# A change to a kernel

A Trainium2 kernel in raw Bass. Each change is traced through the code before it is run; then its result is given, and at the end why.

## The inputs

From the reference program:

~~~python
D_MODEL = 1024
BATCH = 1
SEQ = 512
DEPTH = 1
GRID_W = 64
HEAD_DIM = 64
N_HEADS_DIL = 8
N_HEADS_NA = 8
WIDTH_DIL = N_HEADS_DIL * HEAD_DIM
WIDTH_NA = N_HEADS_NA * HEAD_DIM
DIL_PATTERNS = ((128, 1), (512, 4), (2048, 16))
QUERY_BLOCK = 64
NA_ROWS_MAX = 8
NA_COLS = 16
T5_BUCKETS = 32
T5_MAX_DISTANCE = 1024
D_FF = 2816
CONV_WIDTH = 3
RMS_EPS = 1e-6
IN_SPLITS = (WIDTH_DIL, WIDTH_DIL, WIDTH_DIL, WIDTH_NA, WIDTH_NA, WIDTH_NA, D_MODEL, D_MODEL)
IN_COLS = sum(IN_SPLITS)
DEPTH_2 = 2
CTX_LEN = 256
N_BRANCH = 3
BRANCH_W = 1024
Q_BLOCK = 128
EPS = 1e-6
ROPE_BASE = 10000.0
NEG_INF = -1e30
MLA_HEADS = 8
MLA_NOPE = 64
MLA_ROPE = 32
MLA_V = 128
MLA_Q_RANK = 384
MLA_KV_RANK = 256
DIFF_HEADS = 8
DIFF_HD = 64
DIFF_V = 2 * DIFF_HD
SWA_HEADS = 16
SWA_KV_HEADS = 4
SWA_GROUP = SWA_HEADS // SWA_KV_HEADS
SWA_HD = 64
WINDOW = 128
D_IN = sum(IN_SPLITS_2)
_drawn_inputs = setup_inputs
def setup_inputs(seed=0):
    out = dict(first_inputs(seed))
    for name, value in second_inputs(seed + 1).items():
        if name != "x":
            out[name + "_2"] = value
    return out
def setup_inputs(seed=0):
    import zlib
    import numpy as np
    out = dict(_drawn_inputs(seed))
    spreads = {}
    factors = {'g_mix': 8.0,
     'g_ffn': 3.898,
     'conv_b': 8.0,
     'g_final': 2.714,
     'b_mod_2': 5.188,
     'norm_g_2': 5.635,
     'mla_q_norm_2': 8.0,
     'mla_kv_norm_2': 8.0,
     'diff_lq1_2': 2.911,
     'diff_lk1_2': 8.0,
     'diff_lk2_2': 6.283,
     'diff_subln_2': 8.0,
     'swa_sink_2': 8.0,
     'final_norm_2': 2.865}
    for name, (base, spread) in spreads.items():
        noise = np.random.default_rng([zlib.crc32(name.encode()), seed]).standard_normal(out[name].shape)
        drawn = base * np.exp(spread * noise) if base else spread * noise
        out[name] = __import__('jax').numpy.asarray(drawn.astype(out[name].dtype))
    for name, factor in factors.items():
        out[name] = (out[name] * factor).astype(out[name].dtype)
    return out
~~~

## The kernel

This version passes the check below. Parts that the changes do not touch are left out, as marked.

~~~python
import math
from itertools import islice
from contextlib import ExitStack
import numpy as np
import concourse.bass as bass
from concourse import mybir
F32 = mybir.dt.float32
F32R = mybir.dt.float32r
ACT = mybir.ActivationFunctionType
ALU = mybir.AluOpType
AXX = mybir.AxisListType.X
D = 1024
NK = D // 128
LAT = 512
CTX = 256
TOK = LAT + CTX
# ... lines 17 to 71 left out
class Stage:
# ... lines 73 to 78 left out
    def at(self, base):
        self.base = dict(base)
        return self
def plan():
# ... lines 83 to 88 left out
    for l in range(2):
        cq = l == 0
# ... lines 91 to 106 left out
        st += [Stage("out", name="layer", ctx=cq, l=l)]
    st += [Stage("norm", what="final", nk=8, size=D, ctx=False), Stage("store")]
    now = {}
    def add(s, **kw):
# ... lines 111 to 117 stand in the diff
    for i, s in enumerate(st):
        s.base = dict(now)
        s.index = i
        k = s.kind
        if k == "norm":
            add(s, square=s["nk"], square_mm=s["nk"], rstd=1)
            if s["what"] in ("h1", "h2", "layer"):
                add(s, scaled=8, high=8)
        elif k == "units":
            n, subs = s["n"], s["subs"]
# ... lines 128 to 134 stand in the diff
                add(s, q_mm=n, k_mm=n, kv_ev=n, v_ev=n, z_ev=n, tanh=n, rope_mm=n, roped=n)
            if s["name"] == "diff":
                add(s, vt_in=n, vt_mm=n, v_ev=n, z_ev=n, tanh=n, rope_mm=2 * n, roped=2 * n, o_sq=n, o_ss=n, o_rs=n)
            if s["name"] == "swa":
# ... lines 139 to 170 left out
def program(nc, w, out, scratch_t5, scratch_na):
    stages, totals = plan()
    ctx = ExitStack()
    with ctx:
        def sb(name, shape, dt=F32):
            return ctx.enter_context(nc.sbuf_tensor(name, shape, dt))
# ... lines 177 to 180 left out
        Y = YM[:, 0:NK * TOK].rearrange("p (k t) -> p k t", k=NK)
        M = YM[:, NK * TOK:2 * NK * TOK].rearrange("p (k t) -> p k t", k=NK)
        CT = YM[:, 0:NK * CTX].rearrange("p (k t) -> p k t", k=NK)
        F = YM[:, 0:NF * LAT].rearrange("p (k t) -> p k t", k=NF)
        WRAW = sb("w_raw", [128, 2, NK, 128])
        WR = sb("w_high", [128, 2, NK, 128], F32R)
        WL = sb("w_low", [128, 2, NK, 128], F32R)
# ... lines 188 to 193 stand in the diff
        PP = sb("probs", [128, 5120])
        PT = sb("probsT", [128, 2, LAT])
        VT = sb("vectors", [128, 356])
        ident = sb("ident", [128, 128])
# ... lines 198 to 200 left out
        IDR = sb("ident_r", [128, 128], F32R)
        MASK = {k: sb("mask_" + k, [128, 128], F32R) for k in ("before", "after")}
# ... lines 203 to 217 left out
        PS = ctx.enter_context(nc.psum_tensor("ps", [128, 4096], F32))
        def bank(b, n=512, lo=0):
            return PS[:, 512 * b + lo:512 * b + lo + n]
        SQ = PP[:, 0:2 * TOK].rearrange("p (s t) -> p s t", s=2)
        RS = PP[:, 2 * TOK:3 * TOK]
        TU = PP[:, 3 * TOK:5 * TOK].rearrange("p (s t) -> p s t", s=2)
        P4 = PP[:, 0:4 * TOK].rearrange("p (q t) -> p q t", q=4)
        PC = PP[:, 4 * TOK:4 * TOK + 2 * CTX].rearrange("p (q t) -> p q t", q=2)
# ... lines 226 to 236 left out
        def sem(name):
            return ctx.enter_context(nc.semaphore(name))
        S = {k: sem("s_" + k) for k in totals if k not in ("h", "n")}
# ... lines 240 to 268 left out
        def cnt(s, key, t, per, off):
            return t * per + (s.base[key] + off)
# ... lines 271 to 277 left out
        def load_split(sp, s, t, per, off, parts):
# ... lines 279 to 281 left out
            for dst, src in parts:
                sp.dma_start(WRAW[:, k, dst[0], dst[1]], src).then_inc(s_raw[k], 16)
        def cols(wv, c0, n=128, at=0):
            return [((slice(4 * a, 4 * a + 4), slice(at, at + n)), wv[:, 4 * a:4 * a + 4, bass.ds(c0, n)]) for a in (1, 0)]
        def load_plain(sp, s, t, per, off, parts):
# ... lines 287 to 289 left out
            for dst, src in parts:
                sp.dma_start(WN[:, k, dst[0]:dst[0] + dst[1]].rearrange("p (k m) -> p k m", k=dst[2]), src).then_inc(s_plain[k], 16)
# ... lines 292 to 294 left out
        def sp_setup(sp, s):
            x = w["x"][0].rearrange("(a p) d -> p a d", p=128)
            def rows(dst0, tile, src):
# ... lines 298 to 339 left out
        def sp_stage(sp, s):
# ... lines 341 to 345 left out
            elif k == "units":
                n, nh = s["n"], s["nh"]
                name = s["name"]
                if s["first"]:
                    c0 = 0 if name == "dil" else 1536
# ... lines 351 to 423 left out
        def act_high(act, s, t, per, off):
# ... lines 425 to 431 left out
            act.activation(WR[:, k], WRAW[:, k], ACT.Copy).then_inc(s_high, 1)
        def dve_low(dve, s, t, per, off):
# ... lines 434 to 438 left out
            nc.vector.tensor_tensor(WL[:, k], WRAW[:, k], WR[:, k].bitcast(F32), ALU.subtract).then_inc(s_low, 1)
        def mm(*a, **kw):
            return nc.tensor.matmul(*a, **kw)
# ... lines 442 to 458 left out
        def few(steps, n):
            for _ in range(n):
                next(steps, None)
        def mod_steps(pe, s, t, per, off, col, c):
            kk = plain_slot(s, t, per, off)
# ... lines 464 to 479 left out
        def tgroups(b, ctxq, m=128):
            g = [(0, LAT, PS[0:m, 512 * b:512 * b + 512])]
            if ctxq:
                g.append((LAT, CTX, PS[0:m, 512 * b + 512:512 * b + 768]))
# ... lines 484 to 541 stand in the diff
            name, cq = s["name"], s["cq"]
            res = []
            if s["first"]:
                for j in range(2):
# ... lines 546 to 557 left out
            for c in range(4):
                if name == "swa":
                    qts = [q for q in (c - 1, c, c + 1) if 0 <= q < 4]
                    tiles = []
                    for q in qts:
                        c0, c1 = max(q - 1, 0), min(q + 1, 3)
# ... lines 564 to 568 left out
                res.append((tiles, v(c), PS[r, 5 * 512 + 128 * qts[0]:5 * 512 + 128 * qts[-1] + 128], False, c == 3))
            if cq:
                for c in range(2):
                    res.append(([PC[:, qt, 128 * c:128 * c + 128] for qt in range(2)], v(4 + c), PS[r, 7 * 512:7 * 512 + 256], c == 0, c == 1))
# ... lines 573 to 600 stand in the diff
            n, per = s["items"], s["unroll"] * s["subs"] * s["items"]
            for idx, it in enumerate(items_of(s, i, sub)):
                o = (u * s["subs"] + sub) * n + idx
                for at, args in splits:
# ... lines 605 to 612 left out
                act.activation(it["dst"], src, ACT.Exp, bias=NM[:, idx:idx + 1], accum_out=SL[:, idx:idx + 1]).then_inc(S["exped"], 1)
        def dve_softmax(dve, s, t, u, i, sub, splits):
            n, per = s["items"], s["unroll"] * s["subs"] * s["items"]
            its = items_of(s, i, sub)
            v = nc.vector
            def maxima(idx):
                it, o = its[idx], (u * s["subs"] + sub) * n + idx
                dve.wait_ge(S["scores"], cnt(s, "scores", t, per, o + 1))
                b = 2048 + 1024 * (idx % 2)
                src = PS[:, b + it["lo"]:b + it["hi"]]
                if s["first"]:
                    v.tensor_tensor_reduce(out=it["dst"], in0=src, in1=it["bias"], scale=1.0, scalar=-3.0e38, op0=ALU.add, op1=ALU.max,
                                           accum_out=MX[:, idx:idx + 1])
                    v.drain()
                    v.tensor_scalar(NM[:, idx:idx + 1], MX[:, idx:idx + 1], -1.0, None, ALU.mult).then_inc(S["maxed"], 1)
                elif s["name"] == "swa":
                    h = 2 * i + sub
                    v.tensor_reduce(MX[:, idx:idx + 1], src, AXX, ALU.max, negate=True)
                    v.drain()
                    v.tensor_tensor(NM[:, idx:idx + 1], MX[:, idx:idx + 1], NSK[:, s["l"], h:h + 1], ALU.min).then_inc(S["maxed"], 1)
                else:
                    v.tensor_reduce(NM[:, idx:idx + 1], src, AXX, ALU.max, negate=True).then_inc(S["maxed"], 1)
            def normalise(idx):
                it, o = its[idx], (u * s["subs"] + sub) * n + idx
                dve.wait_ge(S["exped"], cnt(s, "exped", t, per, o + 1))
                one = slice(idx, idx + 1)
                if s["name"] == "swa":
                    v.tensor_tensor(SL[:, one], SL[:, one], SE[:, one], ALU.add)
                    v.drain()
                v.reciprocal(RL[:, one], SL[:, one])
                v.drain()
                if it["map"] == 0:
                    v.tensor_scalar(it["dst"], it["dst"], RL[:, one], None, ALU.mult).then_inc(S["normed"], 1)
                else:
                    v.tensor_scalar(RL[:, one], RL[:, one], NLAM[:, s["l"]:s["l"] + 1], None, ALU.mult)
                    v.drain()
                    v.scalar_tensor_tensor(out=it["acc"], in0=it["dst"], scalar=RL[:, one], in1=it["acc"], op0=ALU.mult,
                                           op1=ALU.add).then_inc(S["normed"], 1)
# ... lines 651 to 658 left out
        def pe_values(pe, s, t, u, i, sub, beside=lambda: None, side=iter(()), first=0, n_side=1):
# ... lines 660 to 667 left out
            def product(c):
# ... lines 669 to 672 left out
                if c == n - 1:
                    last.then_inc(S["o_done"], 1)
            pe.wait_ge(S["normed"], cnt(s, "normed", t, per * s["items"], (po + 1) * s["items"]))
            if s["name"] != "swa":
                pe.wait_ge(S["v_ev"], cnt(s, "v_ev", t, s["unroll"], u + 1))
# ... lines 678 to 686 left out
        def evac_pt(eng, s, t, u, i, sub, which, after=None):
# ... lines 688 to 690 left out
            for c in range(which, n, 2):
                eng.wait_ge(S["transposed"], cnt(s, "transposed", t, per * n, po * n + c + 1))
                b, m = 2048 + 1024 * (c % 2), 128 * len(chs[c][0])
                if which == 0:
                    eng.activation(PT[:, 0, 0:m], PS[:, b:b + m], ACT.Copy).then_inc(S["pt_act"], 1)
                else:
                    nc.vector.tensor_copy(PT[:, 1, 0:m], PS[:, b:b + m]).then_inc(S["pt_dve"], 1)
                if after is not None:
                    after(c)
        def evac_cols(s, b, dst, cq, rows=slice(0, 128)):
            res = [(dst[rows, 0:LAT], PS[rows, 512 * b:512 * b + 512])]
            if cq:
                res.append((dst[rows, LAT:TOK], PS[rows, 512 * b + 512:512 * b + 768]))
            return res
        SCALE = {"dil": 0.125, "na": 0.125, "mla": 96.0 ** -0.5, "diff": 0.125, "swa": 0.125}
        def qk_steps(pe, s, t, u, i, ahead):
            name, cq, ui = s["name"], s["cq"], s["unroll"]
            if ahead and name != "swa":
                pe.wait_ge(S["v_ev"], cnt(s, "v_ev", t, ui, u))
            if name == "swa" and ahead:
                pe.wait_ge(S["roped"], cnt(s, "roped", t, ui, u))
            if name == "mla":
# ... lines 713 to 717 left out
                if ahead:
                    pe.wait_ge(S["z_ev"], cnt(s, "z_ev", t, ui, u))
# ... lines 720 to 726 left out
            elif name == "swa":
                yield from split_steps(pe, s, t, 2, 0, 128, tgroups(0, cq))
            else:
                yield from split_steps(pe, s, t, s["nh"], 0, 128, tgroups(0, cq))
# ... lines 731 to 743 stand in the diff
            rot = TAB["rot_mla" if name == "mla" else "rot_hd"]
            nr = 2 if name == "diff" else 1
            if s["first"]:
                return
            pe.wait_ge(S["rope_in"], cnt(s, "rope_in", t, ui, u + 1))
            mm(PS[0:rows, 0:512], rot[:, :], Q[0:rows, 0:LAT], start=True, stop=True).then_inc(S["rope_mm"], 1)
            if nr == 2:
                mm(PS[:, 1024:1536], rot[:, :], KB[:, 0, 0:LAT], start=True, stop=True).then_inc(S["rope_mm"], 1)
        def v_steps(pe, s, t, u, i):
            name, ui = s["name"], s["unroll"]
# ... lines 754 to 760 stand in the diff
            if name == "mla":
                k = plain_slot(s, t, 2, u)
                for lo, n, ps in vgroups(0):
                    for kc in range(2):
# ... lines 765 to 773 left out
        def pe_turn_v(pe, s, t, u):
            if s["name"] in ("mla", "swa"):
                return
            pe.wait_ge(S["vt_in"], cnt(s, "vt_in", t, s["unroll"], u + 1))
            for tt in range(4 if s["first"] else 6):
                last = nc.tensor.transpose(PS[:, 128 * tt:128 * tt + 128], v_features(s)[:, 128 * tt:128 * tt + 128], ident[:, :])
            last.then_inc(S["vt_mm"], 1)
        def pe_proj_z(pe, s, t, u, i):
            name, ui = s["name"], s["unroll"]
# ... lines 783 to 789 stand in the diff
        def act_proj_qk(act, s, t, u, i, first=False):
            name, cq, ui = s["name"], s["cq"], s["unroll"]
            sc = SCALE[name]
            if name == "mla":
# ... lines 794 to 800 stand in the diff
            per = s["nh"]
# ... lines 802 to 808 stand in the diff
                return
# ... lines 810 to 818 stand in the diff
            tmp = EB[0:rows, 0, 0:LAT]
            v.tensor_tensor(x, x, cos, ALU.mult)
            v.tensor_tensor(tmp, PS[0:rows, 512 * b:512 * b + 512], sin, ALU.mult)
            v.drain()
            v.tensor_tensor(x, x, tmp, ALU.add).then_inc(S["roped"], 1)
            v.drain()
# ... lines 825 to 830 stand in the diff
            if first:
                dve_low(dve, s, t, per, 1)
                if name != "swa":
                    dve_low(dve, s, t, per, 2)
# ... lines 835 to 839 left out
        def act_proj_v(act, s, t, u, i, first=False):
# ... lines 841 to 850 left out
        def dve_proj_v(dve, s, t, u, i, first=False):
# ... lines 852 to 856 left out
            else:
                if s["first"] or first:
                    dve_low(dve, s, t, s["nh"], 3)
                dve.wait_ge(S["vt_mm"], cnt(s, "vt_mm", t, s["unroll"], u + 1))
            nt = 4 if s["first"] else 6
            nc.vector.tensor_copy(VB[:, 0:nt, 0:128], PS[:, 0:128 * nt].rearrange("p (a d) -> p a d", d=128)).then_inc(S["v_ev"], 1)
        def z_off(s, u):
            return {"mla": (2, u), "diff": (4, 3), "swa": (2, 1)}[s["name"]]
        def act_proj_z(act, s, t, u, i):
# ... lines 866 to 872 left out
            act.wait_ge(S["y"], cnt(s, "y", t, s["unroll"] * s["subs"], po))
# ... lines 874 to 876 left out
        def dve_proj_z(dve, s, t, u, i):
# ... lines 878 to 882 left out
            dve.wait_ge(S["tanh"], cnt(s, "tanh", t, s["unroll"], u + 1))
# ... lines 884 to 886 left out
            nc.vector.drain()
        def dve_output(dve, s, t, u, i, sub):
            name, cq, per = s["name"], s["cq"], s["unroll"] * s["subs"]
            po = u * s["subs"] + sub
            v = nc.vector
            if name != "diff":
                dve.wait_ge(S["o_done"], cnt(s, "o_done", t, per, po + 1))
            if s["first"]:
                yk = i + (0 if name == "dil" else 4)
                v.tensor_copy(Y[:, yk, 0:LAT], bank(5)).then_inc(S["y"], 1)
# ... lines 897 to 899 left out
            if name == "diff":
                dve.wait_ge(S["o_rs"], cnt(s, "o_rs", t, per, po + 1))
                for lo, n, b in groups:
                    v.reciprocal(EB[:, 0, lo:lo + n], EB[:, 0, lo:lo + n])
                v.drain()
# ... lines 905 to 907 left out
                v.drain()
            for lo, n, b in groups:
                src = EB[:, 0, lo:lo + n] if name == "diff" else PS[r, 512 * b:512 * b + n]
                dst = Y[r, bass.ds(i, 1), lo:lo + n].rearrange("p a t -> p (a t)") if not isinstance(i, int) else Y[r, i, lo:lo + n]
                last = v.scalar_tensor_tensor(out=dst, in0=src, scalar=0.5, in1=Z[r, lo:lo + n], op0=ALU.mult, op1=ALU.mult)
            last.then_inc(S["y"], 1)
            v.drain()
        def act_osq(act, s, t, u, i):
            cq = s["cq"]
            act.wait_ge(S["o_done"], cnt(s, "o_done", t, s["unroll"], u + 1))
# ... lines 918 to 920 left out
            last.then_inc(S["o_sq"], 1)
            act.wait_ge(S["o_ss"], cnt(s, "o_ss", t, s["unroll"], u + 1))
            for lo, n, b in groups:
                last = act.activation(EB[:, 0, lo:lo + n], bank(b - 1, n), ACT.Sqrt, scale=1.0 / 128, bias=EPSB[:, :])
            last.then_inc(S["o_rs"], 1)
        def pe_oss(pe, s, t, u, i):
            pe.wait_ge(S["o_sq"], cnt(s, "o_sq", t, s["unroll"], u + 1))
# ... lines 928 to 930 left out
            last.then_inc(S["o_ss"], 1)
        def units(eng, s, prologue, step, epilogue):
# ... lines 933 to 937 left out
            else:
                repeat(eng, n, s["unroll"], step)
            epilogue(n // s["unroll"], n % s["unroll"], n)
        def moved(s):
# ... lines 942 to 948 stand in the diff
            name = s["name"]
            if name == "mla":
                return []
            if name == "swa":
                return [(0, (s, t, 2, 2) if sub == 0 else (nxt, t, 2, 1))]
            return [(0, (nxt, t, s["nh"], 1)), (side_plan(s)[1], (nxt, t, s["nh"], 2))]
        def pe_units(pe, s):
            name = s["name"]
            nxt = moved(s)
# ... lines 958 to 965 left out
            n_side = side_plan(s)[0]
# ... lines 967 to 970 left out
                yield from split_steps(pe, s, t, 2, 1, 128, tgroups(2, s["cq"]))
            def late_mods(i, blocks):
                if s["first"]:
                    for e in blocks:
                        j = 4 * i + e + (0 if name == "dil" else 16)
                        if e < 4:
                            yield from mod_steps(pe, s, i, s["nn"], e, bank(1, 2, 2 * j), 0)
# ... lines 978 to 988 stand in the diff
                    pe_scores(pe, s, t, u, i, 0, swa_z(t, u, i), nz)
                    pe_values(pe, s, t, u, i, 0)
                    pe_scores(pe, s, t, u, i, 1, qk_steps(pe, nxt, t, u, i + 1, True), n_side)
# ... lines 992 to 1033 left out
        def load_bias(act, s, i):
            if s["name"] == "dil":
                src = bass.AP(tensor=scratch_t5.tensor, offset=scratch_t5.offset + 2 * i * 131072 + 128,
                              ap=[[1023, 128], [131072, 2], [1, 896]])
                act.dma_start(BT[:, :, :], src).then_inc(S["bias"], 16)
            else:
                for j in range(2):
                    for hf in range(2):
                        off = scratch_na.offset + (2 * i + j) * 64 * 1920 + (1 - hf) * 128 + 63
                        src = bass.AP(tensor=scratch_na.tensor, offset=off, ap=[[1919, 64], [128, 14], [1, 64]])
                        act.dma_start(BT[64 * hf:64 * hf + 64, j, :].rearrange("p (a c) -> p a c", c=64), src).then_inc(S["bias"], 16)
        def act_units(act, s):
            name = s["name"]
            nxt = moved(s)
            def prologue():
                if s["first"]:
# ... lines 1050 to 1055 stand in the diff
            def step(t, u, i):
                act_exps(act, s, t, u, i, 0, splits(s, nxt, t, u, 0))
                if s["first"]:
                    load_bias(act, s, i + 1)
                if name == "swa":
                    evac_pt(act, s, t, u, i, 0, 0, lambda c: act_proj_z(act, s, t, u, i) if c == 0 else None)
# ... lines 1062 to 1070 stand in the diff
                act_proj_z(act, nxt, t, u, i + 1)
            def epilogue(t, u, i):
                act_exps(act, s, t, u, i, 0, splits(s, nxt, t, u, 0) if name == "swa" else [])
                if name == "swa":
# ... lines 1075 to 1088 left out
        def dve_bias(dve, s, i):
            if s["first"]:
                per = 16 if s["name"] == "dil" else 64
                dve.wait_ge(S["bias"], s.base["bias"] + per * (i + 1))
            if s["name"] == "na":
                for j in range(2):
                    bt = BT[:, j, :].rearrange("p (a c) -> p a c", c=64)
                    nc.vector.tensor_tensor(bt, bt, TAB["colmask"][:, :].unsqueeze(1).to_broadcast([128, 14, 64]), ALU.add)
                nc.vector.drain()
        def dve_units(dve, s):
            name = s["name"]
# ... lines 1100 to 1105 stand in the diff
            def step(t, u, i):
# ... lines 1107 to 1112 stand in the diff
                dve_softmax(dve, s, t, u, i, 0, splits(s, nxt, t, u, 0))
                if name == "swa":
                    evac_pt(dve, s, t, u, i, 0, 1, lambda c: dve_proj_z(dve, s, t, u, i) if c == 3 else None)
# ... lines 1116 to 1124 stand in the diff
            def epilogue(t, u, i):
                dve_bias(dve, s, i)
                dve_softmax(dve, s, t, u, i, 0, splits(s, nxt, t, u, 0) if name == "swa" else [])
                if name == "swa":
# ... lines 1129 to 1142 left out
            if name == "na":
# ... lines 1144 to 1146 left out
                nc.vector.drain()
                norm_scale(nc.vector, 1, 32, 0, V_GFFN)
        def norm_source(s, kc):
            what = s["what"]
            if what in ("qn", "kvn"):
                k = kc + (0 if what == "qn" else 3)
                g = VT[:, (V_QN + 3 * s["l"] if what == "qn" else V_KVN + 2 * s["l"]) + kc:][:, 0:1]
                res = [(M[:, k, 0:LAT], 0, LAT, g, None)]
# ... lines 1155 to 1194 left out
        def dve_norm(dve, s):
# ... lines 1196 to 1199 left out
            v.drain()
            split = s["what"] in ("h1", "h2", "layer")
            if split:
                dve_low(dve, Stage("first", h_end=None).at(s.base), 0, 0, 0)
            def low(kc):
# ... lines 1205 to 1208 left out
                v.drain()
            for kc in range(s["nk"]):
                for x, lo, n, a, b in norm_source(s, kc):
                    dst = TU[:, kc % 2, lo:lo + n] if split else x
# ... lines 1213 to 1219 left out
        def pe_stage(pe, s):
# ... lines 1221 to 1249 left out
            elif k == "merge":
                subs = s["subs"]
                def body(t, u, i):
                    for j in range(subs):
# ... lines 1254 to 1261 left out
                        kk = pe_wait_plain(pe, s, t, 2, off)
# ... lines 1263 to 1275 left out
            elif k == "out":
                def body(t, u, i):
                    kk = pe_wait_plain(pe, s, t, 2, u)
# ... lines 1279 to 1304 left out
            elif k == "down":
                for b in range(22):
                    hf, kb = b // 11, b % 11
                    kk = pe_wait_plain(pe, s, 0, 0, b)
# ... lines 1309 to 1318 left out
                    pe_split(pe, s, 0, 0, j, m, tgroups(2 * (j % 2), s["cq"] or j >= 3, m))
# ... lines 1320 to 1415 left out
        def dve_stage(dve, s):
# ... lines 1417 to 1467 left out
            elif k == "merge":
                subs = s["subs"]
                def body(t, u, i):
                    for j in range(subs):
# ... lines 1472 to 1479 left out
                        v.drain()
                        nn = TOK if s["ctx"] else LAT
                        dst = M[:, i, 0:nn] if isinstance(i, int) else M[:, bass.ds(i, 1), 0:nn].rearrange("p a t -> p (a t)")
                        if fresh:
                            v.tensor_scalar(dst, SQ[:, off % 2, 0:nn], 0.5, None, ALU.mult).then_inc(S["merged"], 1)
                        else:
                            v.scalar_tensor_tensor(out=dst, in0=SQ[:, off % 2, 0:nn], scalar=0.5, in1=dst, op0=ALU.mult, op1=ALU.add)\
                             .then_inc(S["merged"], 1)
                        v.drain()
# ... lines 1489 to 1501 left out
            elif k == "out":
                g0 = 16 if l is None else 64 + 24 * l
                def body(t, u, i):
                    dve.wait_ge(s_n, cnt(s, "n", t, 2, u + 1))
                    for lo, n, ps in tgroups(2 * u, s["ctx"]):
                        c = 0 if lo == 0 else 1
                        big = XT if lo == 0 else CT
                        dst = big[:, bass.ds(i, 1), :].rearrange("p a t -> p (a t)")
                        gate = MOD[:, bass.ds(i + g0, 1), c]
                        last = v.scalar_tensor_tensor(out=dst, in0=ps, scalar=gate, in1=dst, op0=ALU.mult, op1=ALU.add)
                    last.then_inc(S["out_ev"], 1)
                repeat(dve, 8, 2, body)
            elif k == "up":
                def gated(t, u, i):
                    dve.wait_ge(S["gelu"], cnt(s, "gelu", t, 2, u + 1))
                    b = 1024 * (u % 2)
                    v.tensor_tensor(F[:, bass.ds(i, 1), :].rearrange("p a t -> p (a t)"), PP[:, b:b + 512], PP[:, b + 512:b + 1024], ALU.mult)
                    v.drain()
                def body(t, u, i):
                    for j in range(2):
# ... lines 1522 to 1528 left out
                        v.drain()
                        v.scalar_tensor_tensor(out=U[:, 1:512], in0=ps[:, 0:511], scalar=cw[0], in1=U[:, 1:512], op0=ALU.mult, op1=ALU.add)
                        v.drain()
                        v.scalar_tensor_tensor(out=U[:, 0:511], in0=ps[:, 1:512], scalar=cw[2], in1=U[:, 0:511], op0=ALU.mult, op1=ALU.add)\
                         .then_inc(S["up_ev"], 1)
# ... lines 1534 to 1546 left out
                v.drain()
# ... lines 1548 to 1556 left out
            elif k == "pre":
                for j in range(6):
                    dve_low(dve, s, 0, 0, j + 1)
                    dve.wait_ge(s_h, s.base["h"] + j + 1)
                    rows = slice(0, 96) if j == 5 else slice(0, 128)
                    dst = Q if j == 5 else M[:, j, :]
                    for d, p in evac_cols(s, 2 * (j % 2), dst, s["cq"] or j >= 3, rows):
                        last = v.tensor_copy(d, p)
# ... lines 1565 to 1571 stand in the diff
                    dve.wait_ge(s_h, s.base["h"] + j + 1)
                    b = 2 * (j % 2)
                    if j < 4:
                        v.tensor_copy(KB[:, j, :], PS[:, 512 * b:512 * b + TOK]).then_inc(S["mm_ev"], 1)
                    else:
                        v.tensor_copy(PP[:, TOK * (j - 4):TOK * (j - 3)], PS[:, 512 * b:512 * b + TOK]).then_inc(S["mm_ev"], 1)
                v.drain()
# ... lines 1579 to 1587 left out
            elif k == "store":
                for kc in range(8):
                    a, hf = kc // 2, kc % 2
                    dve.wait_ge(S["x_t"], s.base["x_t"] + 8 + kc + 1)
                    v.tensor_copy(YM[:, 1024 * a + 512 * hf:1024 * a + 512 * hf + 512], bank(kc)).then_inc(s_out, 1)
        def fence(eng, s):
            eng.drain().then_inc(s_fence, 1)
# ... lines 1595 to 1621 left out
INPUTS = ("x c w_ada b_ada g_mix w_in rel_bias na_rpb w_branch_dil w_branch_na w_out g_ffn w_up conv_w conv_b w_down g_final "
          "c_2 ctx_2 c_ctx_2 w_mod_2 b_mod_2 norm_g_2 w_in_2 mla_q_norm_2 mla_w_uq_2 mla_kv_norm_2 mla_w_ukv_2 diff_lq1_2 diff_lk1_2 "
          "diff_lq2_2 diff_lk2_2 diff_subln_2 swa_sink_2 w_branch_2 w_out_2 final_norm_2").split()
def kernel(**inputs):
    import numpy as _np
# ... lines 1627 to 1633 stand in the diff
    for name, a in shape_constants().items():
        arrays[f"in_const_{name}"] = a
    for key, a in arrays.items():
        w[key[3:]] = nc.dram_tensor(key, a.shape, _mybir.dt.from_np(a.dtype), kind="ExternalInput").ap()
# ... lines 1638 to 1643 left out
~~~

## The check

Each version is built for the chip and then run in the instruction-level simulator with its race detector on. The run must end, and the outputs must be finite and agree with the reference within bounds. A version can fail by a data race, a semaphore race, a deadlock, NaN or inf, wrong values, a read of memory that it has not written, or a refusal by the build. The simulator fills memory that was never written with NaN and refuses most reads of bytes that still belong to an earlier tile.

## Change 1, to the kernel above

~~~diff
--- before.py
+++ after.py
@@ -111,7 +111,7 @@
         for k, v in kw.items():
             now[k] = now.get(k, 0) + v
     keys = ("h n square square_mm rstd scaled high x_t mm_ev rope_in rope_mm roped q_mm k_mm kv_ev vt_in vt_mm v_ev z_ev tanh scores maxed exped normed "
-            "pt_act pt_dve transposed o_done o_sq o_ss o_rs y bias merged up_ev gelu out_ev ctx_in").split()
+            "pt_act pt_dve transposed o_done o_sq o_ss o_rs y bias merged up_ev gelu out_ev ctx_in qk_high qk_low").split()
     for k in keys:
         now[k] = 0
     now["y"] = 1
@@ -128,7 +128,7 @@
             add(s, h=n * s["nh"], n=n * s["nn"], scores=n * subs * s["items"], maxed=n * subs * s["items"],
                 exped=n * subs * s["items"], normed=n * subs * s["items"], transposed=n * subs * s["chunks"],
                 pt_act=n * subs * s["chunks"] // 2, pt_dve=n * subs * s["chunks"] // 2, o_done=n * subs, y=n * subs)
-            add(s, rope_in=n)
+            add(s, rope_in=n, qk_high=n, qk_low=n)
             if s["name"] in ("dil", "na"):
                 add(s, vt_in=n, vt_mm=n, v_ev=n, bias=n * (16 if s["name"] == "dil" else 64))
             if s["name"] == "mla":
@@ -188,6 +188,10 @@
         WN = sb("w_plain", [128, 2, NK * 128])
         Q = sb("qT", [128, TOK])
         KB = sb("kT", [128, 4, TOK])
+        QH = sb("q_high", [128, TOK], F32R)
+        QL = sb("q_low", [128, TOK], F32R)
+        KH = sb("k_high", [128, TOK], F32R)
+        KL = sb("k_low", [128, TOK], F32R)
         BT = KB[:, 1:4, :].rearrange("p a t -> p (a t)")[:, 0:2 * 896].rearrange("p (h c) -> p h c", h=2)
         VB = sb("v", [128, 6, 256])
         Z = sb("z", [128, TOK])
@@ -484,58 +488,43 @@
             return g
         def vgroups(b):
             return [(128 * tt, 128, PS[:, 512 * b + 128 * tt:512 * b + 128 * tt + 128]) for tt in range(6)]
+        def paired(s):
+            return s["first"] or s["name"] == "diff"
         def items_of(s, i, sub):
             name, cq = s["name"], s["cq"]
             res = []
             if s["first"]:
-                for j in range(2):
-                    r = slice(64 * j, 64 * j + 64)
-                    for qt in range(4):
+                for qt in range(4):
+                    for j in range(2):
                         b0 = 384 - 128 * qt
                         bias = BT[:, j, b0:b0 + 512]
-                        res.append(dict(mms=[(0, 512, Q[r, 128 * qt:128 * qt + 128], KB[r, 0, 0:512])], masks=[], lo=0, hi=512,
+                        res.append(dict(rows=slice(64 * j, 64 * j + 64), q=128 * qt, mms=[(0, 512, 0)], masks=[], lo=0, hi=512,
                                         dst=PF[:, j, qt, :], bias=bias, map=0))
                 return res
             maps = 2 if name == "diff" else 1
+            rows = {"mla": [slice(0, 96)], "diff": [slice(0, 64), slice(64, 128)], "swa": [slice(64 * sub, 64 * sub + 64)]}[name]
             for qt in range(4):
                 for m in range(maps):
-                    if name == "mla":
-                        r, kk = slice(0, 96), KB[0:96, 0, :]
-                    elif name == "diff":
-                        r = slice(64 * m, 64 * m + 64)
-                        kk = KB[r, 0, :]
-                    else:
-                        r = slice(64 * sub, 64 * sub + 64)
-                        kk = KB[r, i // 2, :]
-                    qq = Q[r, 128 * qt:128 * qt + 128]
                     lo, masks = 0, []
                     if name == "swa":
                         c0, c1 = max(qt - 1, 0), min(qt + 1, 3)
                         lo = 512 - 128 * (c1 - c0 + 1)
-                        mms = [(lo, 512 - lo, qq, kk[:, 128 * c0:128 * c1 + 128])]
+                        mms = [(lo, 512 - lo, 128 * c0)]
                         if qt > 0:
                             masks.append((lo, "before"))
                         if qt < 3:
                             masks.append((384, "after"))
                     else:
-                        mms = [(0, 512, qq, kk[:, 0:512])]
-                    mms.append((512, CTX, qq, kk[:, LAT:TOK]))
+                        mms = [(0, 512, 0)]
+                    mms.append((512, CTX, LAT))
                     dst = P4[:, qt, lo:TOK] if m == 0 else EB[:, qt % 2, :]
-                    res.append(dict(mms=mms, masks=masks, lo=lo, hi=TOK, dst=dst, map=m, acc=P4[:, qt, :]))
+                    res.append(dict(rows=rows[m], q=128 * qt, mms=mms, masks=masks, lo=lo, hi=TOK, dst=dst, map=m, acc=P4[:, qt, :]))
             if cq:
                 for qt in range(2):
                     for m in range(maps):
-                        if name == "mla":
-                            r, kk = slice(0, 96), KB[0:96, 0, :]
-                        elif name == "diff":
-                            r = slice(64 * m, 64 * m + 64)
-                            kk = KB[r, 0, :]
-                        else:
-                            r = slice(64 * sub, 64 * sub + 64)
-                            kk = KB[r, i // 2, :]
-                        qq = Q[r, LAT + 128 * qt:LAT + 128 * qt + 128]
                         dst = PC[:, qt, :] if m == 0 else EB[:, qt % 2, 0:CTX]
-                        res.append(dict(mms=[(0, CTX, qq, kk[:, LAT:TOK])], masks=[], lo=0, hi=CTX, dst=dst, map=m, acc=PC[:, qt, :]))
+                        res.append(dict(rows=rows[m], q=LAT + 128 * qt, mms=[(0, CTX, LAT)], masks=[], lo=0, hi=CTX, dst=dst, map=m,
+                                        acc=PC[:, qt, :]))
             assert len(res) == s["items"]
             return res
         def chunks_of(s, i, sub):
@@ -573,28 +562,32 @@
             assert len(res) == s["chunks"]
             return res
         TAIL = 4
-        def done_by(n, n_side, idx):
-            return max(n_side - TAIL, 0) * idx // (n - 1)
+        TERMS = ((QH, KH), (QH, KL), (QL, KH))
+        def done_by(s, n_side, group):
+            return max(n_side - TAIL, 0) * (group + 1) // (s["items"] // (2 if paired(s) else 1))
         def pe_scores(pe, s, t, u, i, sub, side, n_side):
-            ui, per = s["unroll"], s["unroll"] * s["subs"]
+            per, n = s["unroll"] * s["subs"], s["items"]
+            size = 2 if paired(s) else 1
             pe.wait_ge(S["y"], cnt(s, "y", t, per, u * s["subs"] + sub))
-            n = s["items"]
-            for idx, it in enumerate(items_of(s, i, sub)):
-                o = (u * s["subs"] + sub) * n + idx
-                if idx >= 2:
-                    pe.wait_ge(S["exped"], cnt(s, "exped", t, per * n, o - 1))
-                b = 2048 + 1024 * (idx % 2)
-                todo = [(lo, nn, a, bb) for lo, nn, a, bb in it["mms"]]
-                last = None
-                for lo, nn, a, bb in todo:
-                    mk = it["masks"] if lo < 512 else []
-                    last = mm(PS[:, b + lo:b + lo + nn], a, bb, start=True, stop=not mk, skip_group_check=True)
-                    for e, (ml, which) in enumerate(mk):
-                        last = mm(PS[:, b + ml:b + ml + 128], IDR[:, :], MASK[which][:, :], start=False, stop=e == len(mk) - 1,
-                                  skip_group_check=True)
-                last.then_inc(S["scores"], 1)
-                if idx:
-                    few(side, done_by(n, n_side, idx) - done_by(n, n_side, idx - 1))
+            its = items_of(s, i, sub)
+            for group in range(n // size):
+                o = (u * s["subs"] + sub) * n + group * size
+                if group * size >= 2:
+                    pe.wait_ge(S["exped"], cnt(s, "exped", t, per * n, o - 2 + size))
+                here = [(its[group * size + e], 2048 + 1024 * ((group * size + e) % 2)) for e in range(size)]
+                for g, (lo, nn, k0) in enumerate(here[0][0]["mms"]):
+                    for e, (qx, kx) in enumerate(TERMS):
+                        for it, b in here:
+                            r, mk = it["rows"], it["masks"] if lo < 512 else []
+                            last = mm(PS[:, b + lo:b + lo + nn], qx[r, it["q"]:it["q"] + 128], kx[r, k0:k0 + nn], start=e == 0,
+                                      stop=e == 2 and not mk, skip_group_check=True)
+                            if e == 2:
+                                for f, (ml, which) in enumerate(mk):
+                                    last = mm(PS[:, b + ml:b + ml + 128], IDR[:, :], MASK[which][:, :], start=False, stop=f == len(mk) - 1,
+                                              skip_group_check=True)
+                                if g == len(it["mms"]) - 1:
+                                    last.then_inc(S["scores"], 1)
+                few(side, done_by(s, n_side, group) - (done_by(s, n_side, group - 1) if group else 0))
             for _ in side:
                 pass
         def act_exps(act, s, t, u, i, sub, splits):
@@ -731,13 +724,14 @@
                 if ahead and name == "diff":
                     pe.wait_ge(S["z_ev"], cnt(s, "z_ev", t, ui, u))
                 if ahead and s["first"]:
-                    pe.wait_ge(S["rope_in"], cnt(s, "rope_in", t, ui, u))
+                    pe.wait_ge(S["qk_low"], cnt(s, "qk_low", t, ui, u))
                 yield from split_steps(pe, s, t, s["nh"], 1, 128, tgroups(2, not s["first"]))
         def side_plan(s):
             q = {"mla": 3}.get(s["name"], 8) * (2 if s["cq"] else 1)
             k = {"mla": 4, "swa": 0}.get(s["name"], 8 if s["first"] else 16)
-            at = min([idx for idx in range(s["items"]) if done_by(s["items"], q + k, idx) >= q] + [s["items"]])
-            return q + k, at + 1
+            size = 2 if paired(s) else 1
+            at = min([g for g in range(s["items"] // size) if done_by(s, q + k, g) >= q] + [s["items"]])
+            return q + k, size * (at + 1)
         def pe_rope(pe, s, t, u, name):
             ui = s["unroll"]
             rows = 96 if name == "mla" else 128
@@ -754,7 +748,7 @@
             if name == "swa":
                 return
             if s["first"]:
-                pe.wait_ge(S["rope_in"], cnt(s, "rope_in", t, ui, u + 1))
+                pe.wait_ge(S["qk_low"], cnt(s, "qk_low", t, ui, u + 1))
                 yield from split_steps(pe, s, t, 3, 2, 128, tgroups(0, False))
                 return
             pe.wait_ge(S["roped"], cnt(s, "roped", t, ui * (2 if name == "diff" else 1), (u + 1) * (2 if name == "diff" else 1)))
@@ -783,7 +777,7 @@
             if s["first"]:
                 return
             if name == "mla":
-                pe.wait_ge(S["rope_in"], cnt(s, "rope_in", t, ui, u + 1))
+                pe.wait_ge(S["roped"], cnt(s, "roped", t, ui, u + 1))
                 pe_split(pe, s, t, 2, u, 128, tgroups(2, s["cq"]))
             elif name == "diff":
                 pe_split(pe, s, t, 4, 3, 128, tgroups(2, s["cq"]))
@@ -794,7 +788,7 @@
                 act.wait_ge(S["kv_ev"], cnt(s, "kv_ev", t, ui, u + 1))
                 for d, p in evac_cols(s, 0, Q, cq, slice(0, 96)):
                     act.activation(d, p, ACT.Copy, scale=sc)
-                for d, p in evac_cols(s, 2, KB[:, 0, :], True, slice(0, 64)):
+                for d, p in evac_cols(s, 2, KH, True, slice(0, 64)):
                     last = act.activation(d, p, ACT.Copy)
                 last.then_inc(S["rope_in"], 1)
                 return
@@ -802,7 +796,7 @@
             if first:
                 act_high(act, s, t, per, 1)
             act.wait_ge(s_h, cnt(s, "h", t, per, 1))
-            for d, p in evac_cols(s, 0, Q, cq):
+            for d, p in evac_cols(s, 0, QH if s["first"] else Q, cq):
                 last = act.activation(d, p, ACT.Copy, scale=sc)
             if name == "swa":
                 last.then_inc(S["rope_in"], 1)
@@ -810,9 +804,39 @@
             if first:
                 act_high(act, s, t, per, 2)
             act.wait_ge(s_h, cnt(s, "h", t, per, 2))
-            for d, p in evac_cols(s, 2, KB[:, 0, :], not s["first"]):
+            for d, p in evac_cols(s, 2, KH if s["first"] else KB[:, 0, :], not s["first"]):
                 last = act.activation(d, p, ACT.Copy)
             last.then_inc(S["rope_in"], 1)
+        def act_qk_high(act, s, t, u, i):
+            name, n = s["name"], TOK if s["cq"] else LAT
+            if s["first"]:
+                return
+            m = 2 if name == "diff" else 1
+            act.wait_ge(S["roped"], cnt(s, "roped", t, s["unroll"] * m, (u + 1) * m))
+            rows = slice(0, 96) if name == "mla" else slice(0, 128)
+            last = act.activation(QH[rows, 0:n], Q[rows, 0:n], ACT.Copy)
+            if name == "diff":
+                last = act.activation(KH[:, :], KB[:, 0, :], ACT.Copy)
+            if name == "swa" and i % 2 == 0:
+                last = act.activation(KH[:, :], KB[:, i // 2, :], ACT.Copy)
+            last.then_inc(S["qk_high"], 1)
+        def dve_qk_low(dve, s, t, u, i):
+            name, n = s["name"], TOK if s["cq"] else LAT
+            v = nc.vector
+            if s["first"]:
+                dve.wait_ge(S["rope_in"], cnt(s, "rope_in", t, s["unroll"], u + 1))
+                v.scalar_tensor_tensor(out=QL[:, 0:LAT], in0=bank(0), scalar=SCALE[name], in1=QH[:, 0:LAT].bitcast(F32),
+                                       op0=ALU.mult, op1=ALU.subtract)
+                v.tensor_tensor(KL[:, 0:LAT], bank(2), KH[:, 0:LAT].bitcast(F32), ALU.subtract).then_inc(S["qk_low"], 1)
+                return
+            dve.wait_ge(S["qk_high"], cnt(s, "qk_high", t, s["unroll"], u + 1))
+            rows = slice(0, 96) if name == "mla" else slice(0, 128)
+            last = v.tensor_tensor(QL[rows, 0:n], Q[rows, 0:n], QH[rows, 0:n].bitcast(F32), ALU.subtract)
+            if name == "diff":
+                last = v.tensor_tensor(KL[:, :], KB[:, 0, :], KH[:, :].bitcast(F32), ALU.subtract)
+            if name == "swa" and i % 2 == 0:
+                last = v.tensor_tensor(KL[:, :], KB[:, i // 2, :], KH[:, :].bitcast(F32), ALU.subtract)
+            last.then_inc(S["qk_low"], 1)
         def dve_rope(dve, s, key_off, t, per, x, rows, b, cos, sin):
             dve.wait_ge(S["rope_mm"], cnt(s, "rope_mm", t, per, key_off + 1))
             v = nc.vector
@@ -825,6 +849,10 @@
         def dve_proj_qk(dve, s, t, u, i, first=False):
             name, ui = s["name"], s["unroll"]
             if name == "mla":
+                dve.wait_ge(S["rope_in"], cnt(s, "rope_in", t, ui, u + 1))
+                for d, p in evac_cols(s, 2, KL, True, slice(0, 64)):
+                    h = KH[0:64, 0:LAT] if d.shape[1] == LAT else KH[0:64, LAT:TOK]
+                    nc.vector.tensor_tensor(d, p, h.bitcast(F32), ALU.subtract)
                 dve_rope(dve, s, u, t, ui, Q[0:96, 0:LAT], 96, 0, TAB["cos_mla"][:, :], TAB["sin_mla"][:, :])
                 return
             per = s["nh"]
@@ -942,7 +970,7 @@
             m = Stage(s.kind, **s.p)
             m.base = dict(s.base)
             for key, per in (("h", s["nh"]), ("n", s["nn"]), ("v_ev", 1), ("vt_in", 1), ("vt_mm", 1), ("z_ev", 1), ("rope_in", 1), ("tanh", 1), ("kv_ev", 1),
-                             ("roped", 2 if s["name"] == "diff" else 1), ("rope_mm", 2 if s["name"] == "diff" else 1), ("y", s["subs"])):
+                             ("qk_high", 1), ("qk_low", 1), ("roped", 2 if s["name"] == "diff" else 1), ("rope_mm", 2 if s["name"] == "diff" else 1), ("y", s["subs"])):
                 m.base[key] += per
             return m
         def splits(s, nxt, t, u, sub):
@@ -978,11 +1006,7 @@
                         elif name == "dil":
                             yield from mod_steps(pe, s, i, s["nn"], e, bank(1, 2, 64 + 2 * i), 1)
             def wait_q(t, u):
-                if s["first"]:
-                    pe.wait_ge(S["rope_in"], cnt(s, "rope_in", t, s["unroll"], u + 1))
-                else:
-                    m = 2 if name == "diff" else 1
-                    pe.wait_ge(S["roped"], cnt(s, "roped", t, s["unroll"] * m, (u + 1) * m))
+                pe.wait_ge(S["qk_low"], cnt(s, "qk_low", t, s["unroll"], u + 1))
             def step(t, u, i):
                 wait_q(t, u)
                 if name == "swa":
@@ -1050,6 +1074,7 @@
                     act.wait_ge(s_scr, 16 * 10)
                     load_bias(act, s, 0)
                 act_proj_qk(act, s, 0, 0, 0, True)
+                act_qk_high(act, s, 0, 0, 0)
                 act_proj_v(act, s, 0, 0, 0, True)
                 if name != "swa":
                     act_proj_z(act, s, 0, 0, 0)
@@ -1062,9 +1087,11 @@
                     act_exps(act, s, t, u, i, 1, splits(s, nxt, t, u, 1))
                     act_proj_qk(act, nxt, t, u, i + 1)
                     evac_pt(act, s, t, u, i, 1, 0)
+                    act_qk_high(act, nxt, t, u, i + 1)
                     return
                 act_proj_qk(act, nxt, t, u, i + 1)
                 evac_pt(act, s, t, u, i, 0, 0, lambda c: act_high(act, nxt, t, 4, 3) if name == "diff" and c == 2 else None)
+                act_qk_high(act, nxt, t, u, i + 1)
                 if name == "diff":
                     act_osq(act, s, t, u, i)
                 act_proj_v(act, nxt, t, u, i + 1)
@@ -1100,6 +1127,7 @@
             nxt = moved(s)
             def prologue():
                 dve_proj_qk(dve, s, 0, 0, 0, True)
+                dve_qk_low(dve, s, 0, 0, 0)
                 dve_proj_v(dve, s, 0, 0, 0, True)
                 if name != "swa":
                     dve_proj_z(dve, s, 0, 0, 0)
@@ -1107,6 +1135,8 @@
                 def beside(c):
                     if c == 1:
                         dve_proj_qk(dve, nxt, t, u, i + 1)
+                        if s["first"]:
+                            dve_qk_low(dve, nxt, t, u, i + 1)
                     if c == 3 and name == "diff":
                         dve_low(dve, nxt, t, 4, 3)
                 dve_bias(dve, s, i)
@@ -1116,9 +1146,12 @@
                     dve_output(dve, s, t, u, i, 0)
                     dve_softmax(dve, s, t, u, i, 1, splits(s, nxt, t, u, 1))
                     evac_pt(dve, s, t, u, i, 1, 1, beside)
+                    dve_qk_low(dve, nxt, t, u, i + 1)
                     dve_output(dve, s, t, u, i, 1)
                     return
                 evac_pt(dve, s, t, u, i, 0, 1, beside)
+                if not s["first"]:
+                    dve_qk_low(dve, nxt, t, u, i + 1)
                 dve_output(dve, s, t, u, i, 0)
                 dve_proj_v(dve, nxt, t, u, i + 1)
                 dve_proj_z(dve, nxt, t, u, i + 1)
@@ -1565,7 +1598,9 @@
                     last.then_inc(S["mm_ev"], 1)
                 v.drain()
                 dve_rope(dve, s, 0, 0, 1, Q[0:96, 0:LAT], 96, 0, TAB["cos_mla"][:, :], TAB["sin_mla"][:, :])
-                v.tensor_copy(KB[64:96, 0, :], Q[64:96, :])
+                v.tensor_copy(KH[64:96, :], Q[64:96, :])
+                v.drain()
+                v.tensor_tensor(KL[64:96, :], Q[64:96, :], KH[64:96, :].bitcast(F32), ALU.subtract)
             elif k == "swapre":
                 for j in range(6):
                     dve_low(dve, s, 0, 0, j + 1)
@@ -1627,7 +1662,7 @@
     import concourse.bacc as _bacc
     from concourse import mybir as _mybir
     from concourse.bass_utils import run_bass_kernel_spmd as _run
-    nc = _bacc.Bacc("TRN2", target_bir_lowering=False, num_devices=1)
+    nc = _bacc.Bacc("TRN2", target_bir_lowering=False, num_devices=1, dynamic_dma_scratch_size=1024)
     arrays, w = {}, {}
     for name in INPUTS:
         arrays[f"in_{name}"] = _np.ascontiguousarray(inputs[name])
~~~

### Trace

1. The hunks, in order.
   - `plan` adds semaphore keys `qk_high` and `qk_low`, and `add(s, rope_in=n, qk_high=n, qk_low=n)` for unit stages.
   - `program` adds four SBUF tensors `QH, QL, KH, KL` of `[128, 768]` F32R.
   - `items_of` now carries `rows`, `q` and a key start. The first-branch items are ordered qt outer, j inner.
   - `pe_scores` runs three product terms, in pairs for first and diff; banks 4 to 7, waits on `exped`. `done_by` and `side_plan` count groups.
   - `qk_steps`, `v_steps` and `wait_q` wait on `qk_low`. The mla branch of `pe_proj_z` waits on `roped`.
   - `act_proj_qk` writes QH/KH in first stages, and KH rows 0:64 in mla.
   - New `act_qk_high` and `dve_qk_low`; `dve_proj_qk` fills KL for mla.
   - `moved` shifts the two new keys by 1. Calls are added to the ACT and DVE prologues and steps.
   - The `pre` stage writes KH/KL rows 64:96. The build call sets `dynamic_dma_scratch_size=1024`.

2. Space. Each new tensor costs 768 × 4 = 3072 bytes per partition, 12288 bytes for four. The Trainium skill gives a 16 KiB descriptor carveout for DMAs issued from GpSimd. If the new argument sizes that carveout, 15360 bytes come back, more than is added. The printed DMAs go through `sp` and `act`, which are hardware-generated. The total cannot be formed from the printed lines.

3. Pair banks. For group 0, items 0 and 1 use `2048 + 1024 * (idx % 2)`, columns 2048 (bank 4) and 3072 (bank 6), each with bank 5 or 7 for context keys. Could the two row halves write one bank? Rows 0:64 write banks 4/5 and rows 64:128 write banks 6/7, so they stay apart. Each bank sees one `start=e == 0`, then two accumulating terms and any masks: a clean group.

4. Reuse of the score banks. A paired group waits `exped` for `o - 2 + 2 = o`. Group 1 has o = 2 in unit 0 and needs items 0 and 1 exponentiated. Group 3 has o = 6 and needs items 0 to 5. Unpaired, the offset is `o - 1`, as before. `scores` is incremented once per item, on the third term of the last region, item 0 before item 1, which matches `o + 1` in `maxima`.

5. Side work for first stages: q + k = 16, items 8, four groups. `done_by` gives 12*(g+1)//4 = 3, 6, 9, 12, so `at` = 2 and the split lands at item 6. After group 2 PE has issued 9 side steps, all 8 of q among them, and this needs no exp beyond item 3. A split at item 6 that needs q finished is satisfied. For diff with context, 28*(g+1)//6 = 4, 9, 14, 18 against q = 16 gives item 8 of 12. This closes.

6. First-stage data. ACT writes QH from bank 0, then KH from bank 2, and increments `rope_in`. DVE waits `rope_in`, reads both banks and the high parts, writes QL and KL, and increments `qk_low` on the later write. Each op has one PSUM input, which the Trainium skill allows VectorE. PE's v product into bank 0 waits `qk_low` for u+1, and the next k product into bank 2 waits it for u. Those overwrites are ordered. Whether the v side starts before chunk 1's evacuation rests on left-out lines.

7. mla data. ACT writes KH 0:64 and DVE subtracts it from banks 2 and 3 after `rope_in`. `pe_proj_z` now waits `roped`, later on the same DVE queue, before reusing bank 2. Rows 64:96 come from `pre`, copy then `v.drain()` then subtract, all starting at partition 64, so the same-quadrant rule for two SBUF inputs holds.

8. Semaphore accounting for `qk_low`. The plan adds n per unit stage. In first stages `v.tensor_tensor(KL[:, 0:LAT], ...).then_inc(S["qk_low"], 1)` runs once per unit; in the others `last.then_inc(S["qk_low"], 1)` does. Prologue plus n-1 steps gives n. Plan and code agree.

9. Semaphore accounting for `qk_high`. The plan line stands at the level of the general `add(s, h=...)`, before `if s["name"] in ("dil", "na")`, so it also counts dil and na. Who increments in those stages? The only incrementing line is `last.then_inc(S["qk_high"], 1)` at the end of `act_qk_high`, and that function begins with `if s["first"]:` / `return`. The first branch of `dve_qk_low` increments only `qk_low`. So dil and na leave the semaphore at 0 while `now["qk_high"]` grows.

10. The size of the gap. Each of dil and na has 8 heads, two to a unit, so n = 4 each and the base grows by 8. `s.base = dict(now)` hands this to the next unit stages. Could the wait ignore the base? `cnt` returns `t * per + (s.base[key] + off)`, so it is included. `moved` adds 1 more for the next unit, consistent with the step but filling no gap.

11. The first non-first unit stage, taken as mla. In the prologue ACT waits `roped`, copies Q to QH and raises `qk_high` from 0 to 1. DVE's `dve_qk_low` executes `dve.wait_ge(S["qk_high"], cnt(s, "qk_high", t, s["unroll"], u + 1))`, which asks for 8 + 0 + 1 = 9. DVE is in order and stops there, so `qk_low` is not raised.

12. Can ACT run ahead to 9? After its prologue ACT enters `act_exps`, which needs `scores`. PE's `wait_q` waits `qk_low` for u + 1, which DVE has not given. So `qk_high` stays at 1. A compensating increment elsewhere is not printed; the conditional keys `tanh`, `rope_mm` and `roped` are added only for the stages that increment them, so for them the base is an exact running total.

13. Weighing. Pairing, bank reuse and first-stage ordering hold on the printed lines, and space looks covered. The `qk_high` surplus of 8 is independent of schedule: DVE waits for 9, PE waits for DVE, ACT waits for PE. The forecast is a deadlock at the first mla, diff or swa unit after the dil and na stages.

Verdict before the run: it deadlocks (chance of passing: 4 in 100).

### Result

The version deadlocked.

~~~text
DeadlockException: Deadlock detected!
simulate(): machine quiescent with 12 timeline(s) still parked — deadlock:
  Core 0: DVE waits for ACT, ACT waits for DVE.
  The program has branches, so an instruction said to be still to come may never run.
  Core 0: DVE is stuck at I-16662 (TensorTensor, kernel.py:834): s_qk_high (Sem136) is 1 and must be >= 9. ACT I-13166 (Activation, kernel.py:817) would add 1, but comes 25 instructions after I-13115, where ACT is stuck; 26 more instructions would add to it.
  Core 0: ACT is stuck at I-13115 (Activation, kernel.py:606): s_maxed (Sem119) is 64 and must be >= 65. DVE I-16681 (TensorReduce, kernel.py:627) would add 1, but comes 9 instructions after I-16662, where DVE is stuck; 239 more instructions would add to it.
  Core 0: PL is stuck at I-2088
~~~

## Trying a fix

Steps 9 to 11 found this fault. DVE's wait for `s_qk_high` >= 9 is base 8, from four dil and four na units, plus 1; the sole increment is ACT's prologue one. `s_maxed` at 64 of 65 marks the end of those eight units. The PL line is cut.

~~~diff
--- before.py
+++ after.py
@@ -129,5 +129,5 @@
                 exped=n * subs * s["items"], normed=n * subs * s["items"], transposed=n * subs * s["chunks"],
                 pt_act=n * subs * s["chunks"] // 2, pt_dve=n * subs * s["chunks"] // 2, o_done=n * subs, y=n * subs)
-            add(s, rope_in=n, qk_high=n, qk_low=n)
+            add(s, rope_in=n, qk_high=0 if s["name"] in ("dil", "na") else n, qk_low=n)
             if s["name"] in ("dil", "na"):
                 add(s, vt_in=n, vt_mm=n, v_ev=n, bias=n * (16 if s["name"] == "dil" else 64))
~~~

With dil and na adding nothing, the first later unit waits for 0 + 0 + 1 = 1, which ACT has given. Later stages raise `qk_high` once in the prologue and once per step, which is n. `qk_low` is raised in every stage and keeps its count. The mla, diff and swa paths now run for the first time, so a race or a wait order in left-out lines may show; the printed waits look closed. Chance of passing: 83 in 100.

The patched version passed the check.

The run confirms the count in `plan`: with `qk_high` left out for dil and na the program ends and agrees with the reference; it was not run on a chip. The patch cures the fault and gives up no part of the change and no overlap. "the sole increment is ACT's prologue one" holds only up to the stop: the message lists "26 more instructions" after ACT's next. No other printed place needs mending.

## Why change 1 failed

The rule that decides the case comes from the code: for a key that is waited on and that no stage raises ahead for the next one, a stage's base, with any constant the wait adds for increments that the plan leaves out (as the 8 for `x_t`), must equal the increments that the earlier stages really make. Before the change `qk_high` did not exist, so no wait asked for it.

The wait is in the program, so a chip would hang too (not run); the Trainium skill's page "Debugging Trainium Hangs" lists unsatisfiable semaphore waits as a cause.

The trace in hindsight. The forecast was right, by the right cause. Steps 9 to 11 decided it: the early return, the surplus of 8 and the wait for 9 against 1. The message confirms the 9 against 1; the early return is in the printed code, and the repair bears out the surplus.

Step 12 names the wrong wait in "`act_exps`, which needs `scores`" (it needs them only through DVE's `maxima`), and step 13 is false in "ACT waits for PE". The message has ACT waiting on `s_maxed`, which DVE must give, so the cycle is DVE and ACT directly. The `act_exps` wait lines are left out, but its printed `bias=NM[:, idx:idx + 1]` reads the value whose write raises `maxed`.

Step 11 took the stage to be mla; the message does not name it but bears it out. In it one TensorReduce raises `s_maxed`, which swa leaves to a `tensor_tensor`, and the next `s_qk_high` increment is at kernel.py:817, the copy of `Q` to `QH`, where diff would put it on the later copy to `KH`. The patched version settles the space doubt of step 2 for the build and the v-side doubt of step 6 for the simulator only.

To carry over. When a new semaphore's running base is planned for every stage of a kind, check that each such stage reaches an increment, early returns included; a stage that returns first leaves every later wait asking for too much.
